# A change to a kernel

A Trainium2 kernel in Tile. Each change is traced through the code before it is run; then its result is given, and at the end why.

## The inputs

From the reference program:

~~~python
D_MODEL = 2048
BATCH = 1
SEQ = 256
DEPTH = 2
N_EVEN = (DEPTH + 1) // 2
N_ODD = DEPTH // 2
N_MEM = 256
ROPE_THETA = 500000.0
ROT_FRAC = 4
EPS = 1e-6
Q_BLOCK = 128
MLA_HEADS = 8
MLA_Q_RANK = 512
MLA_KV_RANK = 256
MLA_NOPE = 128
MLA_ROPE = 64
MLA_V = 128
MOBA_HEADS = 8
MOBA_DH = 128
MOBA_BLOCK = 256
MOBA_TOPK = 3
MOBA_QCHUNK = 32
SWA_HEADS = 16
SWA_KV_HEADS = 2
SWA_DH = 64
SWA_WINDOW = 128
DIL_HEADS = 6
DIL_DH = 128
DIL_PATTERNS = ((128, 1), (512, 4), (2048, 16))
MEM_HEADS = 4
MEM_DH = 128
MEMQ_W = MEM_HEADS * MEM_DH
EVEN_VW = MLA_HEADS * MLA_V + MOBA_HEADS * MOBA_DH + MEMQ_W
EVEN_SPLITS = (MLA_Q_RANK, MLA_KV_RANK, MLA_ROPE, 3 * MOBA_HEADS * MOBA_DH, MEMQ_W, EVEN_VW)
EVEN_IN = sum(EVEN_SPLITS)
ODD_VW = SWA_HEADS * SWA_DH + DIL_HEADS * DIL_DH + MEMQ_W
ODD_SPLITS = ((SWA_HEADS + 2 * SWA_KV_HEADS) * SWA_DH, 3 * DIL_HEADS * DIL_DH, MEMQ_W, ODD_VW)
ODD_IN = sum(ODD_SPLITS)
kernel_name = "hybrid_mla_moba_swa_dilated_memory"
def setup_inputs(seed: int = 0) -> dict:
    key = jax.random.key(seed)
    ks = jax.random.split(key, 20)
    def dense(k, shape):
        return jax.random.normal(k, shape, jnp.float32) * shape[-2] ** -0.5
    def gain(k, shape):
        return 1.0 + 0.02 * jax.random.normal(k, shape, jnp.float32)
    return {
        "x": jax.random.normal(ks[0], (BATCH, SEQ, D_MODEL), jnp.float32),
        "mem": jax.random.normal(ks[1], (BATCH, N_MEM, D_MODEL), jnp.float32),
        "ev_norm_g": gain(ks[2], (N_EVEN, D_MODEL)),
        "ev_w_in": dense(ks[3], (N_EVEN, D_MODEL, EVEN_IN)),
        "ev_q_norm_g": gain(ks[4], (N_EVEN, MLA_Q_RANK)),
        "ev_w_uq": dense(ks[5], (N_EVEN, MLA_Q_RANK, MLA_HEADS * (MLA_NOPE + MLA_ROPE))),
        "ev_kv_norm_g": gain(ks[6], (N_EVEN, MLA_KV_RANK)),
        "ev_w_ukv": dense(ks[7], (N_EVEN, MLA_KV_RANK, MLA_HEADS * (MLA_NOPE + MLA_V))),
        "ev_mem_norm_g": gain(ks[8], (N_EVEN, D_MODEL)),
        "ev_w_mem_kv": dense(ks[9], (N_EVEN, D_MODEL, 2 * MEMQ_W)),
        "ev_w_out": dense(ks[10], (N_EVEN, EVEN_VW, D_MODEL)),
        "od_norm_g": gain(ks[11], (N_ODD, D_MODEL)),
        "od_w_in": dense(ks[12], (N_ODD, D_MODEL, ODD_IN)),
        "od_sinks": 0.5 * jax.random.normal(ks[13], (N_ODD, SWA_HEADS), jnp.float32),
        "od_mem_norm_g": gain(ks[14], (N_ODD, D_MODEL)),
        "od_w_mem_kv": dense(ks[15], (N_ODD, D_MODEL, 2 * MEMQ_W)),
        "od_w_out": dense(ks[16], (N_ODD, ODD_VW, D_MODEL)),
        "final_norm_g": gain(ks[17], (D_MODEL,)),
    }
def setup_inputs(seed=0):
    import zlib
    import numpy as np
    out = dict(_drawn_inputs(seed))
    spreads = {}
    factors = {'ev_norm_g': 8.0,
     'ev_q_norm_g': 8.0,
     'ev_kv_norm_g': 8.0,
     'ev_mem_norm_g': 8.0,
     'od_norm_g': 8.0,
     'od_sinks': 180.256,
     'od_mem_norm_g': 8.0,
     'final_norm_g': 22.65}
    for name, (base, spread) in spreads.items():
        noise = np.random.default_rng([zlib.crc32(name.encode()), seed]).standard_normal(out[name].shape)
        drawn = base * np.exp(spread * noise) if base else spread * noise
        out[name] = __import__('jax').numpy.asarray(drawn.astype(out[name].dtype))
    for name, factor in factors.items():
        out[name] = (out[name] * factor).astype(out[name].dtype)
    return out
~~~

## The kernel

This version passes the check below. Parts that the changes do not touch are left out, as marked.

~~~python
from collections import deque
from contextlib import ExitStack
import numpy as np
import concourse.bass as bass
import concourse.tile as tile
from concourse import mybir
from concourse._compat import with_exitstack
F32 = mybir.dt.float32
F32R = mybir.dt.float32r
AF = mybir.ActivationFunctionType
OP = mybir.AluOpType
PSUM = bass.MemoryType.PSUM
DRAM = bass.MemoryType.DRAM
S = 256
D = 2048
EPS = 1e-6
NEG = -1e30
HB = 4
# ... lines 19 to 49 stand in the diff
            w = mats[mat] if rows is None else mats[mat][rows]
            w = w[:, np.concatenate(cols)].reshape(kt, 128, len(cols), 128)
            at = [j for j, t in enumerate(self.order) if t[0] == i]
            out[at] = w[[self.order[j][2] for j in at], :, [self.order[j][1] for j in at], :]
        return out.reshape(-1, 8, 128, 128).transpose(0, 2, 1, 3).reshape(-1)
_P64 = np.concatenate([np.arange(0, 16), np.arange(32, 48), np.arange(16, 32), np.arange(48, 64)])
KORD0 = [16, 17, 18, 19] + list(range(16))
KORD1 = [14, 15, 16, 17] + list(range(14))
def _gate0(kt):
    return _cols(4416 + kt * 128)
def _rows1():
    r = []
    for k in KORD1:
        if k < 8:
            r.append(np.concatenate([_cols(k * 64, 64), _cols((k + 8) * 64, 64)]))
        else:
            r.append(_cols(k * 128))
    return np.concatenate(r)
def _gate1(kt):
    if kt < 8:
        return 4096 + np.concatenate([_cols(kt * 64, 64), _cols((kt + 8) * 64, 64)])
# ... lines 71 to 78 stand in the diff
    add("qm0", "b", w, [_cols(3904 + 128 * h) for h in range(4)], 16)
    kpe = np.concatenate([768 + _P64, 768 + _P64])
    add("c0", "b", w, [_cols(128 * m) for m in range(6)] + [kpe], 16)
    add("gA0", "b", w, [_gate0(k) for k in range(16, 20)], 16)
    uq = []
    for h in range(8):
        uq.append(_cols(192 * h))
        if h % 2 == 0:
            uq.append(np.concatenate([192 * h + 128 + _P64, 192 * (h + 1) + 128 + _P64]))
    for g in range(2):
        add(f"ukvv{g}", "a", "ev_w_ukv", np.concatenate([_cols(256 * h + 128) for h in range(4 * g, 4 * g + 4)]), 2)
        parts = [(w, [_gate0(4 * g + j) for j in range(4)], 16, None),
                 ("ev_w_ukv", [_cols(256 * h) for h in range(4 * g, 4 * g + 4)], 2, None),
                 ("ev_w_uq", uq[6 * g:6 * g + 6], 4, None)]
        order = []
        for j in range(4):
# ... lines 95 to 98 left out
            if j % 2 == 0:
                order += [(2, (1, 0, 4)[j], k) for k in range(4)]
        p.append((f"mla{g}", Grp("b", parts, order)))
    for g in range(2):
        hs = range(4 * g, 4 * g + 4)
        add(f"bv{g}", "a", w, _cols(2880 + 512 * g, 512), 16)
        kq = []
        for h in hs:
            kq += [_cols(1856 + 128 * h), _cols(832 + 128 * h)]
# ... lines 108 to 114 stand in the diff
    add("qm1", "b", w, [_cols(3584 + 128 * h) for h in range(4)], 16)
    add("v1a", "a", w, np.concatenate([_cols(1152), _cols(2816, 384)]), 16)
    qc = [np.concatenate([_cols(64 * j, 64), _cols(64 * (j + 8), 64)]) for j in range(8)]
    add("c1", "b", w, [_cols(1024)], 16)
    order = [14, 15, 16, 17, 0, 1, 2, 3]
    for j in range(8):
        add(f"qc{j}", "b", w, [qc[j]], 16)
        add(f"g1{j}", "b", w, [_gate1(order[j])], 16)
    add("v1b", "a", w, _cols(3200, 384), 16)
    order = [4, 5, 6, 7, 8, 9]
    for h in range(6):
        add(f"d{h}", "b", w, [_cols(2048 + 128 * h), _cols(1280 + 128 * h)], 16)
# ... lines 127 to 137 stand in the diff
        inv = (f(1.0) / (f(500000.0) ** (np.arange(0, rot, 2, dtype=f) / f(rot)))).astype(f)
        ang = (np.arange(S, dtype=f)[:, None] * inv[None, :]).astype(f)
        return np.cos(ang).T.astype(f), np.sin(ang).T.astype(f)
    c = np.zeros((128, C_LAY + 2 * NLAY), f)
    c[:, C_ID:C_ID + 128] = np.eye(128, dtype=f)
# ... lines 143 to 168 left out
    l1[:, 512:896] = blocks(np.where((dist >= 0) & (dist <= 127), f(0), f(NEG)))
    cnt = ((dist >= 0) & (dist <= 128)).astype(f) + ((dist >= 0) & (dist % 4 == 0)) \
        + ((dist >= 0) & (dist % 16 == 0))
    ln = np.log(np.maximum(cnt, 1.0).astype(np.float64)) * np.sqrt(128.0)
# ... lines 173 to 179 stand in the diff
    wp = ctx.enter_context(tc.tile_pool(name="wp", bufs=1))
    work = ctx.enter_context(tc.tile_pool(name="work", bufs=1))
    ps = ctx.enter_context(tc.tile_pool(name="ps", bufs=1, space=PSUM))
    dram = ctx.enter_context(tc.tile_pool(name="dram", bufs=1, space=DRAM))
    ctx.enter_context(tc.manual_schedule())
    class Free:
        def __init__(self, name, n, shape, pool=None):
            self.name = name
            self.free = deque((pool or pers).tile(shape, F32, name=f"{name}{i}") for i in range(n))
            self.low = n
        def get(self):
            assert self.free, f"no {self.name} left"
            t = self.free.popleft()
            self.low = min(self.low, len(self.free))
            return t
        def put(self, t):
            self.free.append(t)
    bufA = pers.tile([128, 18, 512], F32R, name="bufA")
# ... lines 198 to 204 stand in the diff
    mhalf = pers.tile([128, 2], F32, name="mhalf")
    Rm = pers.tile([128, 256], F32, name="Rm")
    rm = pers.tile([128, 2], F32, name="rm")
    kpe = pers.tile([128, 256], F32, name="kpe")
    vz = pers.tile([128, 2, 2, 128], F32, name="vz")
    qk = Free("qk", NQK, [128, 256])
    big = Free("big", NBIG, [128, 1024])
    osg = qk
    banks = Free("at", 4, [128, 512], ps)
    ident = cst[:, C_ID:C_ID + 128]
    x1d = dram.tile([4, 128, 1024], F32, name="x1d")
    def wtile(tag, n=256, bufs=2):
        return work.tile([128, n], F32, name=tag, tag=tag, bufs=bufs)
    sizes, offs = [], []
    first = {}
    o = 0
    for name, g in plan:
        first[name] = len(sizes)
# ... lines 223 to 227 left out
    inserts = {}
    inserts[0] = [("m", 0, 0)]
    inserts[1] = [("m", 0, 1)]
    inserts[2] = [("m", 0, 2), ("m", 0, 3)]
    for j in range(4):
        inserts[4 + j] = [("x", 0, j)]
    inserts[8] = [("c",)]
# ... lines 235 to 248 stand in the diff
        if it[0] == "w":
            i = it[1]
            n = sizes[i]
            t = wp.tile([128, 1024], F32, name="raw", tag="raw", bufs=RB)
            src = bass.AP(tensor=wall.tensor, offset=wall.offset + offs[i], ap=[[n, 128], [1, n]])
            nc.sync.dma_start(t[:, :n], src)
            raws[it] = t
        elif it[0] in "ms":
# ... lines 257 to 270 stand in the diff
            if it[0] in "wms":
                if st8["inflight"] == RB:
                    return
# ... lines 274 to 280 stand in the diff
            raw = raws.pop(it)
# ... lines 282 to 290 stand in the diff
            gc, dst = (G_EVM, bufB) if L == 0 else (G_ODM, bufA)
            for k in range(4):
                kt = 4 * j + k
                m = raw[:, 256 * k:256 * (k + 1)]
                g = gn[:, gc + kt:gc + kt + 1]
                nc.scalar.activation(dst[:, kt, 0:256], m, AF.Copy, scale=g)
                nc.vector.scalar_tensor_tensor(dst[:, kt, 256:512], m, g, dst[:, kt, 0:256].bitcast(F32),
                                               op0=OP.mult, op1=OP.subtract)
# ... lines 299 to 305 stand in the diff
                yield
            raw = msq.popleft()
            for k in range(2):
                sumsq(accm, raw[:, 512 * k:512 * (k + 1)], j + k == 0, nc.gpsimd)
# ... lines 310 to 320 stand in the diff
        if first:
# ... lines 322 to 328 stand in the diff
    ctl = {"i": 0, "gap": 0, "pace": 5, "max": 4, "heads": 0}
    def launch(g):
        active.append(g)
    def head(g):
        ctl["heads"] += 1
        yield from g
        ctl["heads"] -= 1
    def run_bg():
        ctl["gap"] += 1
        if queue and ctl["heads"] < ctl["max"] and ctl["gap"] >= ctl["pace"]:
            active.append(head(queue.popleft()))
            ctl["gap"] = 0
        for g in list(active):
            try:
                next(g)
            except StopIteration:
                active.remove(g)
# ... lines 346 to 378 stand in the diff
        ctl["i"] = i + 1
    pos = {"g": 0}
    def run(name, xv, evac):
        nm, g = plan[pos["g"]]
        assert nm == name, (nm, name)
        pos["g"] += 1
        cur = {}
        if g.kind == "b":
            tiles = g.order
# ... lines 388 to 406 left out
        else:
            n = g.nc
            def piece(k0):
                def mm(hi, lo, half, done):
# ... lines 411 to 416 left out
                    for t in range(2):
# ... lines 418 to 420 left out
                        nc.tensor.matmul(p, xh, hi[:, w], start=kt == 0, stop=False, skip_group_check=True)
                        nc.tensor.matmul(p, xh, lo[:, w], start=False, stop=False, skip_group_check=True)
                        nc.tensor.matmul(p, xl, hi[:, w], start=False, stop=kt == g.kt - 1,
                                         skip_group_check=True)
                    if kt == g.kt - 1:
                        done.append(g_evac([cur[0][1], cur[1][1]], lambda: evac(0, [cur[0][0], cur[1][0]])))
                return mm
            for k0 in range(0, g.kt, 2):
                step(piece(k0))
# ... lines 430 to 438 stand in the diff
    def rope(t, cs, sn, n, mask):
        sw = wtile("rope")
# ... lines 441 to 451 stand in the diff
        pc = banks.get()
        for t in range(2):
            for h in range(2):
                nc.tensor.matmul(pc[:, t:t + 1], acc[:, 256 * h + 128 * t:256 * h + 128 * t + 128], ones[:, 0:1],
                                 start=h == 0, stop=h == 1)
        s = wtile("st", 8, 8)
# ... lines 458 to 469 stand in the diff
        yield
        yield
        yield
        pb = pc
        for t in range(2):
            nc.tensor.matmul(pb[:, 128 * t:128 * t + 128], rb[:, 128 * t:128 * t + 128], ident,
                             start=True, stop=True)
        yield
        nc.scalar.activation(R, pb[:, 0:256], AF.Copy)
        banks.put(pb)
        if flag is not None:
            flag.append(1)
    def norm_split(src, gcol, R, dst):
# ... lines 483 to 506 stand in the diff
            y = wtile("y")
            nc.vector.tensor_tensor(y, po[:, 0:256], sg, op=OP.mult)
# ... lines 509 to 515 stand in the diff
            banks.put(po)
            OT[kt] = t
    def g_gate(kt, gf):
        yield
        e = wtile("e", bufs=3)
        nc.scalar.activation(e, gf, AF.Tanh, scale=0.5)
        nc.scalar.activation(e, e, AF.Copy, bias=0.5, scale=0.5)
        yield
        if kt in OT:
            o_ = OT.pop(kt)
            nc.gpsimd.tensor_tensor(gf, gf, o_, op=OP.mult)
            y = wtile("y")
# ... lines 528 to 534 stand in the diff
            SG[kt] = t
# ... lines 536 to 542 stand in the diff
    CUTS2 = (slice(0, 256), slice(256, 512))
    def g_softmax(sc, cuts, mask, scale, sink, out):
        P = wtile("P", 512, 4)
        s = wtile("st", 8, 8)
        out.append(P)
        if mask is None:
            nc.vector.tensor_reduce(s[:, 0:2], sc.rearrange("p (t k) -> p t k", t=2),
                                    axis=mybir.AxisListType.X, op=OP.max)
# ... lines 551 to 560 left out
        src = sc if mask is None else P
        for t, c in enumerate(cuts):
            nc.scalar.activation(P[:, c], src[:, c], AF.Exp, bias=s[:, 2 + t:3 + t], scale=scale,
                                 accum_out=s[:, 4 + t:5 + t])
        if sink is not None:
            nc.scalar.activation(s[:, 6:8], s[:, 2:4], AF.Exp, bias=snk[:, 0, sink:sink + 1])
        yield
# ... lines 568 to 576 stand in the diff
        for dst, b in enumerate(blocks):
            nc.tensor.transpose(pt[:, 128 * dst:128 * dst + 128], P[:, 128 * b:128 * b + 128], ident)
        T = wtile("PT", 512, 2)
        out.append(T)
        n = 128 * len(blocks)
        yield
        nc.scalar.activation(T[:, 0:n], pt[:, 0:n], AF.Copy)
# ... lines 584 to 591 left out
    def pv3(po, T, v0, v1, st=True, sp=True):
        nc.tensor.matmul(po[:, 0:256], v0, T[:, 0:256], start=st, stop=False, skip_group_check=True)
        nc.tensor.matmul(po[:, 128:256], v1, T[:, 256:384], start=False, stop=sp, skip_group_check=True)
    class Hold:
        def __init__(self, t, n):
            self.t, self.n = t, n
            self.ready = False
            self.t2 = False
# ... lines 600 to 603 left out
    def g_causal(kt, parts, vt, vo, mask, scale, free, hold):
# ... lines 605 to 611 left out
        P, T = [], []
# ... lines 613 to 618 left out
    def g_swa(j, q, kc, scale):
        B, P, T = [], [], []
        while len(banks.free) < 2:
            yield
        for s in range(2):
            B.append(banks.get())
            r = slice(64 * s, 64 * s + 64)
            scores3(B[s], [(q[r], kc[r])])
# ... lines 627 to 633 stand in the diff
        gs = [g_transposed(P[s], B[s], (0, 1, 2), T) for s in range(2)]
        for _ in range(3):
            for g in gs:
                next(g)
# ... lines 638 to 640 left out
        banks.put(B[1])
        yield
        yield from g_finish(j, B[0])
    def g_mem(kt, q, k, vt, vo, hold):
# ... lines 645 to 655 left out
        P, T = [], []
# ... lines 657 to 663 left out
        yield from g_finish(kt, b)
    def after(n, g):
        for _ in range(n):
            yield
        yield from g
    def v_evac(dst):
# ... lines 670 to 675 stand in the diff
    nc.scalar.activation(warm, ones[:, 0:2], AF.Exp)
    nc.gpsimd.memset(mhalf, -0.5)
    nc.gpsimd.memset(vz, 0.0)
    accm = wtile("acc", 512)
    dma_ahead()
    def xv(buf):
        return lambda kt: buf[:, kt, :]
    def nv(buf, flag):
        def x(kt):
            n = 0
            while kt not in flag:
# ... lines 687 to 689 left out
                print("x", kt, "forced", n)
            return buf[:, kt, :]
        return x
# ... lines 693 to 713 stand in the diff
            yield
        yield from g_rms(accm, D, Rm, rm, mflag)
        while not VMh.t2:
            yield
        for h in range(4):
            nc.gpsimd.tensor_tensor(KM[h], KM[h], Rm, op=OP.mult)
        for t in range(2):
            nc.vector.tensor_scalar(VM[:, t, :], VM[:, t, :], rm[:, t:t + 1], None, op0=OP.mult)
        yield
        VMh.ready = True
    VMh = Hold(big.get(), 4)
    VM = VMh.t.rearrange("p (t c) -> p t c", t=2)
    def vm0_evac(m, cur):
# ... lines 727 to 735 stand in the diff
        consume(stream[st8["use"]])
        st8["use"] += 1
        dma_ahead()
    run("mk0", xv(bufB), km_evac)
    run("mv0", xv(bufB), vm0_evac)
# ... lines 741 to 747 stand in the diff
    run("qm0", nv(bufA, xflag), qm_evac)
    CR = [None] * 6
    accq, acck = wtile("acc", 512), wtile("acc", 512)
    cflag = []
    Rc = pers.tile([128, 256], F32, name="Rc")
    def g_cn(acc, n, ms, gc, flag):
# ... lines 754 to 771 stand in the diff
            sumsq(acck[:, 256 * (m % 2):256 * (m % 2) + 256], CR[m], True)
        if m == 3:
            launch(g_cn(accq, 512, range(4), G_Q, cflag))
        if m == 5:
            launch(g_cn(acck, 256, range(4, 6), G_KV, cflag))
    run("c0", xv(bufA), c_evac)
    run("gA0", xv(bufA), gate_evac(range(16, 20)))
    assert len(cflag) == 2
    cq = lambda kt: bufB[:, 8 + kt, :]
    ckv = lambda kt: bufB[:, 12 + kt, :]
    QN, QR, KN = [None] * 8, [None] * 4, [None] * 8
    causal = lay[:, 512:896]
    def mla_group(g):
        V = Hold(big.get(), 4)
        Vv = V.t.rearrange("p (t c) -> p t c", t=2)
        h0 = 4 * g
# ... lines 788 to 798 stand in the diff
                QR[2 * g + pair] = t
            else:
                QN[h + r // 2] = t
            if r:
# ... lines 803 to 805 left out
                free = [QN[h + s], KN[h + s]] + ([qr] if s else [])
# ... lines 807 to 812 left out
    for g in range(2):
        V = Hold(big.get(), 4)
        Vv = V.t.rearrange("p (t c) -> p t c", t=2)
        run(f"bv{g}", xv(bufA), v_evac(Vv))
        KB = {}
        def kq_evac(base, V=V, Vv=Vv, KB=KB):
# ... lines 819 to 825 stand in the diff
                    queue.append(after(3, g_causal(8 + h, [(t, KB[m - 1])], Vv, 128 * (h % 4), causal,
                                                   128.0 ** -0.5, [t, KB[m - 1]], V)))
            return evac
        run(f"bqk{g}", xv(bufA), kq_evac(4 * g))
    run("gC0", xv(bufA), gate_evac(range(8, 16)))
    def yv(order):
        buf, done = Y["buf"], Y["done"]
        def x(k):
            kt = order[k]
            n = 0
            while kt not in done:
                run_bg()
                n += 1
            if n:
# ... lines 840 to 866 stand in the diff
    VMh.ready = True
    VM = VMh.t.rearrange("p (t c) -> p t c", t=2)
    run("mv1", xv(bufA), vm_evac)
    Y["buf"], Y["done"] = bufA, set()
    YM = 14
    run("qm1", nv(bufB, x1flag), qm_evac)
    V0, V1 = Hold(big.get(), 3), Hold(big.get(), 3)
    V0v = V0.t[:, 0:768].rearrange("p (t c) -> p t c", t=2)
    V1v = V1.t[:, 0:768].rearrange("p (t c) -> p t c", t=2)
    def v1a_evac(m, cur):
        for t in range(2):
# ... lines 878 to 895 stand in the diff
    run("c1", xv(bufB), kc_evac)
    order = [14, 15, 16, 17, 0, 1, 2, 3]
    for j in range(8):
        run(f"qc{j}", xv(bufB), qc_evac(j))
        run(f"g1{j}", xv(bufB), gate_evac([order[j]]))
    run("v1b", xv(bufB), v1b_evac)
    KD = {}
# ... lines 903 to 909 stand in the diff
                Vv = V0v if h < 3 else V1v
                queue.append(after(3, g_causal(8 + h, [(t, KD[m - 1])], Vv, 128 * (h % 3), lay[:, 896:1280],
                                               128.0 ** -0.5, [t, KD[m - 1]], V0 if h < 3 else V1)))
        return evac
    for h in range(6):
        run(f"d{h}", xv(bufB), d_evac(h))
# ... lines 916 to 937 stand in the diff
    a = {k: np.asarray(v) for k, v in inputs.items()}
    mats = {k: a[k][0] for k in ("ev_w_in", "ev_w_uq", "ev_w_ukv", "ev_w_mem_kv", "ev_w_out",
# ... lines 940 to 951 stand in the diff
    nc = _bacc.Bacc("TRN2", target_bir_lowering=False, num_devices=1)
    args = [nc.dram_tensor("in_" + k, v.shape, mybir.dt.from_np(v.dtype), kind="ExternalInput").ap()
            for k, v in arrays.items()]
    args.append(nc.dram_tensor("out", (4, 128, 4 * S), F32, kind="ExternalOutput").ap())
# ... lines 956 to 960 stand in the diff
~~~

## The check

Each version is built for the chip and then run in the instruction-level simulator with its race detector on. The run must end, and the outputs must be finite and agree with the reference within bounds. A version can fail by a data race, a semaphore race, a deadlock, NaN or inf, wrong values, a read of memory that it has not written, or a refusal by the build. The simulator fills memory that was never written with NaN and refuses most reads of bytes that still belong to an earlier tile. Tile gives a tile its slot at its first write; tiles of one tag take their slots in the order in which the code first writes them, while other ready work may be reordered; a deadlock over slots is found when the kernel is built. The race detector takes semaphore waits and drains, with what follows from them, as order. Queue order serves between TensorE's matmuls and transposes, except in the row-tile case below; on another engine it does not order a compute instruction's write after an earlier compute instruction's read, whatever the distance. It also counts as data races, when nothing orders them, two engines on one PSUM bank and 32-partition quadrant, reads included; two matmuls from different row tiles of one tiling mode into one bank and quadrant; and two Pool instructions in which different Q7 cores both read or both write the same 16 partitions, the cores being counted from each operand's start partition. A wait on an engine's compute instruction covers its earlier compute instructions. Most reads of SBUF or PSUM bytes last written under another tensor's name are refused, padding included.

## Change 1, to the kernel above

~~~diff
--- before.py
+++ after.py
@@ -19,31 +19,28 @@
 RB = 4
 AHEAD = HB - 1
 NQK = 11
-NBIG = 5
+NBIG = 6
+XGAP = (3, 5)
 def _cols(start, n=128):
     return np.arange(start, start + n)
 class Grp:
-    def __init__(self, kind, parts, order=None, late=0):
+    def __init__(self, kind, parts, order=None):
         self.kind, self.parts = kind, parts
         if kind == "b":
             if order is None:
                 (_, cols, kt, _), = parts
-                nm = len(cols)
-                order = [(0, m, k) for m in range(nm) for k in range(kt)]
-                if late:
-                    head = [(0, m, k) for m in range(2) for k in range(kt - late)]
-                    head += [(0, m, k) for m in range(2) for k in range(kt - late, kt)]
-                    order[:2 * kt] = head
+                order = [(0, m, k) for m in range(len(cols)) for k in range(kt)]
             self.order = order
             assert len(order) % 8 == 0
             self.sizes = [1024] * (len(order) // 8)
         else:
-            self.mat, self.cols, self.kt, _ = parts[0]
+            self.mat, self.cols, self.kt, self.rows = parts[0]
             self.nc = len(self.cols)
             self.sizes = [2 * self.nc] * (self.kt // 2)
     def pack(self, mats):
         if self.kind == "a":
-            w = mats[self.mat][:, self.cols].reshape(self.kt // 2, 2, 128, self.nc)
+            w = mats[self.mat] if self.rows is None else mats[self.mat][self.rows]
+            w = w[:, self.cols].reshape(self.kt // 2, 2, 128, self.nc)
             return w.transpose(0, 2, 1, 3).reshape(-1)
         out = np.empty((len(self.order), 128, 128), np.float32)
         for i, (mat, cols, kt, rows) in enumerate(self.parts):
@@ -71,8 +68,8 @@
     return 4096 + _cols(kt * 128)
 def _plan():
     p = []
-    def add(name, kind, mat, cols, kt, rows=None, late=0):
-        p.append((name, Grp(kind, [(mat, cols, kt, rows)], late=late)))
+    def add(name, kind, mat, cols, kt, rows=None):
+        p.append((name, Grp(kind, [(mat, cols, kt, rows)])))
     w = "ev_w_in"
     add("mk0", "b", "ev_w_mem_kv", [_cols(128 * h) for h in range(4)], 16)
     add("mv0", "a", "ev_w_mem_kv", _cols(512, 512), 16)
@@ -108,7 +105,8 @@
         add(f"bqk{g}", "b", w, kq, 16)
     add("gC0", "b", w, [_gate0(k) for k in range(8, 16)], 16)
     rows0 = np.concatenate([_cols(128 * k) for k in KORD0])
-    add("wo0", "b", "ev_w_out", [_cols(128 * m) for m in range(16)], 20, rows0, late=2)
+    for j in range(4):
+        add(f"wo0{j}", "a", "ev_w_out", _cols(512 * j, 512), 20, rows0)
     w = "od_w_in"
     add("mk1", "b", "od_w_mem_kv", [_cols(128 * h) for h in range(4)], 16)
     add("mv1", "a", "od_w_mem_kv", _cols(512, 512), 16)
@@ -127,11 +125,12 @@
         if h < 3:
             add(f"g1{8 + h}", "b", w, [_gate1(order[h])], 16)
     add("gC1", "b", w, [_gate1(k) for k in (7, 8, 9, 10, 11, 12, 13)], 16)
-    add("wo1", "b", "od_w_out", [_cols(128 * m) for m in range(16)], 18, _rows1(), late=2)
+    for j in range(4):
+        add(f"wo1{j}", "a", "od_w_out", _cols(512 * j, 512), 18, _rows1())
     return p
 C_ID, C_R32C, C_R32S, C_LAY = 0, 128, 384, 640
 NLAY = 1280
-G_EV, G_EVM, G_OD, G_ODM, G_FIN, G_Q, G_KV = 0, 16, 32, 48, 64, 80, 84
+G_EV, G_EVM, G_OD, G_ODM, G_Q, G_KV = 0, 16, 32, 48, 64, 68
 def _consts():
     f = np.float32
     def tab(rot):
@@ -173,7 +172,7 @@
     l1[:, 896:1280] = blocks(np.where(cnt > 0, ln, NEG).astype(f))
     return c
 @with_exitstack
-def body(ctx, tc, xT, memT, wall, gains, sinks, consts, out):
+def body(ctx, tc, xr, memT, wall, gains, fing, sinks, consts, out):
     nc = tc.nc
     plan = _plan()
     pers = ctx.enter_context(tc.tile_pool(name="pers", bufs=1))
@@ -198,7 +197,7 @@
     bufB = pers.tile([128, 20, 512], F32R, name="bufB")
     cst = pers.tile([128, C_LAY], F32, name="cst")
     lay = pers.tile([128, NLAY], F32, name="lay")
-    gn = pers.tile([128, 86], F32, name="gn")
+    gn = pers.tile([128, 70], F32, name="gn")
     snk = pers.tile([128, 2, 16], F32, name="snk")
     ones = pers.tile([128, 128], F32, name="ones")
     warm = pers.tile([128, 2], F32, name="warm")
@@ -235,14 +234,16 @@
     for j in range(4):
         inserts[9 + 2 * j] = [("s", 0, j)]
     for j in range(4):
-        inserts[first["gC0"] + 3 + 3 * j] = [("x", 1, j)]
-        inserts[first["wo0"] + 4 + 4 * j] = [("m", 1, j)]
-        inserts[first["wo1"] + (-4, -2, 4, 10)[j]] = [("x", 2, j)]
+        inserts[first["wo00"] + 2 + 8 * j] = [("x", 1, j)]
+        inserts[first["wo00"] + 4 + 8 * j] = [("m", 1, j)]
+        inserts[first["wo10"] + 2 + 7 * j] = [("x", 2, j)]
+    for j in range(2):
+        inserts[first["wo10"] + 4 + 7 * j] = [("g", j)]
     stream = []
     for i in range(npieces):
         stream += inserts.get(i, [])
         stream.append(("w", i))
-    X = {}
+    X, XB = {}, {}
     st8 = {"dma": 0, "use": 0, "inflight": 0}
     raws, splits = {}, {}
     def issue(it):
@@ -257,14 +258,19 @@
             t = wp.tile([128, 1024], F32, name="raw", tag="raw", bufs=RB)
             nc.sync.dma_start(t, memT[it[2]])
             raws[it] = t
+        elif it[0] == "g":
+            t = big.get()
+            nc.sync.dma_start(t, bass.AP(tensor=fing.tensor, offset=fing.offset + 1024 * it[1], ap=[[0, 128], [1, 1024]]))
+            GF.append(t)
         elif it[0] == "c":
             nc.sync.dma_start(cst, consts[:, 0:C_LAY])
             nc.sync.dma_start(lay, consts[:, C_LAY:C_LAY + NLAY])
             nc.sync.dma_start(snk[:, 0, :], bass.AP(tensor=sinks.tensor, offset=sinks.offset, ap=[[0, 128], [1, 16]]))
         else:
             t = big.get()
-            nc.sync.dma_start(t, xT[it[2]] if it[1] < 2 else x1d[it[2]])
-            X[it[1], it[2]] = t
+            nc.sync.dma_start(t, xr[it[2]] if it[1] < 2 else x1d[it[2]])
+            X[it[1], it[2]] = t.rearrange("p (t c) -> p t c", t=2)
+            XB[it[1], it[2]] = t
     def dma_ahead():
         while st8["dma"] < len(stream):
             it = stream[st8["dma"]]
@@ -274,7 +280,8 @@
                 st8["inflight"] += 1
             issue(it)
             st8["dma"] += 1
-    def consume(it):
+    later = []
+    def consume(it, late=False):
         if it[0] == "w":
             i = it[1]
             n = sizes[i]
@@ -282,9 +289,15 @@
             hi = wp.tile([128, 1024], F32R, name="hi", tag="hi", bufs=HB)
             lo = wp.tile([128, 1024], F32R, name="lo", tag="lo", bufs=HB)
             nc.scalar.activation(hi[:, :n], raw[:, :n], AF.Copy)
-            nc.vector.tensor_tensor(lo[:, :n], raw[:, :n], hi[:, :n].bitcast(F32), op=OP.subtract)
             splits[i] = (hi, lo)
-            st8["inflight"] -= 1
+            def sub():
+                nc.vector.tensor_tensor(lo[:, :n], raw[:, :n], hi[:, :n].bitcast(F32), op=OP.subtract)
+                st8["inflight"] -= 1
+                dma_ahead()
+            if late:
+                later.append(sub)
+            else:
+                sub()
         elif it[0] == "m":
             _, L, j = it
             raw = raws.pop(it)
@@ -299,7 +312,7 @@
             st8["inflight"] -= 1
         elif it[0] == "s":
             msq.append(raws.pop(it))
-    msq = deque()
+    msq, GF = deque(), []
     def g_msq():
         for j in range(4):
             while not msq:
@@ -310,11 +323,11 @@
                 yield
             st8["inflight"] -= 1
             dma_ahead()
-    def ensure(n):
+    def ensure(n, late=False):
         n = min(n, npieces)
         while n not in splits and st8["use"] < len(stream) and (n < npieces):
             it = stream[st8["use"]]
-            consume(it)
+            consume(it, late and it == ("w", n))
             st8["use"] += 1
             dma_ahead()
     def sumsq(acc, src, first, eng=None):
@@ -322,7 +335,7 @@
             nc.scalar.activation(acc, src, AF.Square)
         else:
             n = src.shape[-1]
-            t = wtile("sq", 512)
+            t = wtile("sq", 512, 1)
             nc.scalar.activation(t[:, 0:n], src, AF.Square)
             (eng or nc.vector).tensor_tensor(acc, acc, t[:, 0:n], op=OP.add)
     active, queue = [], deque()
@@ -346,33 +359,41 @@
     mmring = deque()
     def mmtile():
         if len(mmring) == 4:
-            old = mmring.popleft()
-            assert old["evac"] is not None
-            if not old["done"]:
-                old["done"] = True
-                old["evac"]()
-        mmring.append({"evac": None, "done": False})
+            mmring.popleft()["force"]()
+        mmring.append({})
         return ps.tile([128, 512], F32, name="mm", tag="mm", bufs=4), mmring[-1]
     def g_evac(slots, evac):
+        it = evac()
+        left = [1]
+        def force():
+            if left:
+                left.clear()
+                for _ in it:
+                    pass
         for r in slots:
-            r["evac"] = evac
-        yield
-        if not slots[-1]["done"]:
-            for r in slots:
-                r["done"] = True
-            evac()
+            r["force"] = force
+        yield
+        while left:
+            try:
+                next(it)
+            except StopIteration:
+                left.clear()
+                return
+            yield
     def step(halves):
         i = ctl["i"]
         ensure(i)
         done = []
         halves(*splits[i], 0, done)
+        while later:
+            later.pop(0)()
         for g in done:
             launch(g)
         run_bg()
         done = []
         halves(*splits[i], 1, done)
         del splits[i]
-        ensure(i + AHEAD)
+        ensure(i + AHEAD, True)
         for g in done:
             launch(g)
         run_bg()
@@ -430,9 +451,11 @@
     def fold(p, o):
         t = wtile("tmp", bufs=3)
         nc.scalar.activation(t, p[:, 256:512], AF.Copy)
+        yield
         nc.vector.tensor_tensor(o, p[:, 0:256], t, op=OP.add)
     def split(src, dst):
         nc.scalar.activation(dst[:, 0:256], src, AF.Copy)
+        yield
         nc.vector.tensor_tensor(dst[:, 256:512], src, dst[:, 0:256].bitcast(F32), op=OP.subtract)
     SH16 = [(i + 16) % 32 for i in range(32)]
     SH8 = [i ^ 8 if i < 16 else i for i in range(32)]
@@ -441,11 +464,22 @@
         nc.vector.stream_shuffle(sw[0:n], t[0:n], mask)
         nc.gpsimd.tensor_tensor(t[0:n], t[0:n], cs[0:n], op=OP.mult)
         nc.gpsimd.tensor_tensor(sw[0:n], sw[0:n], sn[0:n], op=OP.mult)
-        nc.vector.tensor_tensor(t[0:n], t[0:n], sw[0:n], op=OP.add)
+        def add():
+            yield
+            nc.vector.tensor_tensor(t[0:n], t[0:n], sw[0:n], op=OP.add)
+        launch(add())
     def rope32(t):
         rope(t, cst[:, C_R32C:C_R32C + 256], cst[:, C_R32S:C_R32S + 256], 32, SH16)
     def rope_l(t, mask):
         rope(t, lay[:, 0:256], lay[:, 256:512], 128, mask)
+    def rsqrt(s, n, r):
+        nc.vector.tensor_scalar(s[:, 0:2], s[:, 0:2], 1.0 / n, EPS, op0=OP.mult, op1=OP.add)
+        nc.gpsimd.tensor_tensor(s[:, 2:4], s[:, 0:2], mhalf, op=OP.pow)
+        yield
+        nc.vector.tensor_tensor(s[:, 4:6], s[:, 2:4], s[:, 2:4], op=OP.mult)
+        nc.vector.tensor_tensor(s[:, 4:6], s[:, 4:6], s[:, 0:2], op=OP.mult)
+        nc.vector.tensor_scalar(s[:, 4:6], s[:, 4:6], -0.5, 1.5, op0=OP.mult, op1=OP.add)
+        nc.vector.tensor_tensor(r, s[:, 4:6], s[:, 2:4], op=OP.mult)
     def g_rms(acc, n, R=None, col=None, flag=None):
         while not banks.free:
             yield
@@ -458,12 +492,8 @@
         yield
         if col is None:
             col = s[:, 6:8]
-        nc.vector.tensor_scalar(s[:, 0:2], pc[:, 0:2], 1.0 / n, EPS, op0=OP.mult, op1=OP.add)
-        nc.gpsimd.tensor_tensor(s[:, 2:4], s[:, 0:2], mhalf, op=OP.pow)
-        nc.vector.tensor_tensor(s[:, 4:6], s[:, 2:4], s[:, 2:4], op=OP.mult)
-        nc.vector.tensor_tensor(s[:, 4:6], s[:, 4:6], s[:, 0:2], op=OP.mult)
-        nc.vector.tensor_scalar(s[:, 4:6], s[:, 4:6], -0.5, 1.5, op0=OP.mult, op1=OP.add)
-        nc.vector.tensor_tensor(col, s[:, 4:6], s[:, 2:4], op=OP.mult)
+        nc.vector.tensor_copy(s[:, 0:2], pc[:, 0:2])
+        yield from rsqrt(s, n, col)
         rb = wtile("rb", 256, 1)
         for t in range(2):
             nc.vector.tensor_scalar(rb[:, 128 * t:128 * t + 128], ones, col[:, t:t + 1], None, op0=OP.mult)
@@ -483,24 +513,58 @@
         t = wtile("nrm")
         g = gn[:, gcol:gcol + 1]
         nc.gpsimd.tensor_tensor(t, src, R, op=OP.mult)
+        yield
         nc.scalar.activation(dst[:, 0:256], t, AF.Copy, scale=g)
+        yield
         nc.vector.scalar_tensor_tensor(dst[:, 256:512], t, g, dst[:, 0:256].bitcast(F32),
                                        op0=OP.mult, op1=OP.subtract)
-    def g_xnorm(L, xi, acc, dst, R, flag):
-        yield from g_rms(acc, D, R)
+    def rowsq(src, acc):
+        nc.scalar.activation(wtile("sq", 512, 1), src, AF.Square, accum_out=acc)
+    def g_rstd(ss, r, n):
+        s = wtile("st", 8, 8)
+        nc.vector.tensor_reduce(s[:, 0:2], ss, axis=mybir.AxisListType.X, op=OP.add)
+        yield from rsqrt(s, n, r)
+    def g_xnorm(L, xi, r, dst, flag):
         gc = G_EV if L == 0 else G_OD
-        for kt in range(16):
-            src = X[xi, kt // 4][:, 256 * (kt % 4):256 * (kt % 4 + 1)]
-            norm_split(src, gc + kt, R, dst[:, kt, :])
-            flag.append(kt)
-            if kt % 4 == 3:
-                big.put(X.pop((xi, kt // 4)))
-            if kt % 4 != 1:
+        def quarter(j):
+            xn = X.pop((xi, j))
+            for t in range(2):
+                nc.vector.tensor_scalar(xn[:, t, :], xn[:, t, :], r[:, t:t + 1], None, op0=OP.mult)
+            yield
+            yield
+            yield
+            while len(banks.free) < 2:
+                yield
+            bs = [banks.get(), banks.get()]
+            for h in range(2):
+                for k in range(2):
+                    for t in range(2):
+                        c = 256 * h + 128 * k
+                        nc.tensor.transpose(bs[h][:, 256 * k + 128 * t:256 * k + 128 * t + 128],
+                                            xn[:, t, c:c + 128], ident)
+            big.put(XB.pop((xi, j)))
+            yield
+            for h in range(2):
+                for k in range(2):
+                    kt = 4 * j + 2 * h + k
+                    g = gn[:, gc + kt:gc + kt + 1]
+                    src = bs[h][:, 256 * k:256 * k + 256]
+                    nc.scalar.activation(dst[:, kt, 0:256], src, AF.Copy, scale=g)
+                    nc.vector.scalar_tensor_tensor(dst[:, kt, 256:512], src, g, dst[:, kt, 0:256].bitcast(F32),
+                                                   op0=OP.mult, op1=OP.subtract)
+                    flag.append(kt)
+                banks.put(bs[h])
+                if h == 0:
+                    yield
+        for j in range(4):
+            launch(quarter(j))
+            for _ in range(XGAP[L]):
                 yield
     Y, SG, OT = {}, {}, {}
     def put_y(kt, y):
-        split(y, Y["buf"][:, kt, :])
-        Y["done"].add(kt)
+        dst, done = Y["buf"][:, kt, :], Y["done"]
+        yield from split(y, dst)
+        done.add(kt)
     def g_finish(kt, po):
         if kt in SG:
             sg = SG.pop(kt)
@@ -509,7 +573,7 @@
             osg.put(sg)
             banks.put(po)
             yield
-            put_y(kt, y)
+            yield from put_y(kt, y)
         else:
             t = osg.get()
             nc.scalar.activation(t, po[:, 0:256], AF.Copy)
@@ -528,7 +592,7 @@
             nc.vector.tensor_tensor(y, gf, e, op=OP.mult)
             osg.put(o_)
             yield
-            put_y(kt, y)
+            yield from put_y(kt, y)
         else:
             t = osg.get()
             nc.gpsimd.tensor_tensor(t, gf, e, op=OP.mult)
@@ -536,7 +600,7 @@
     def gate_evac(kts):
         def evac(m, p):
             gf = wtile("gf", bufs=4)
-            fold(p, gf)
+            yield from fold(p, gf)
             launch(g_gate(kts[m], gf))
         return evac
     CUTS3 = (slice(0, 128), slice(128, 384))
@@ -568,9 +632,11 @@
         if sink is not None:
             nc.vector.tensor_tensor(s[:, 4:6], s[:, 4:6], s[:, 6:8], op=OP.add)
         nc.vector.reciprocal(s[:, 6:8], s[:, 4:6])
+        yield
         c0, c1 = cuts
         nc.scalar.activation(P[:, c1], P[:, c1], AF.Copy, scale=s[:, 7:8])
         nc.vector.tensor_scalar(P[:, c0], P[:, c0], s[:, 6:7], None, op0=OP.mult)
+        yield
         yield
         yield
     def g_transposed(P, pt, blocks, out):
@@ -627,7 +693,7 @@
         qk.put(q)
         yield
         gs = [g_softmax(B[s], CUTS3, lay[:, 512:896], scale, j + 8 * s, P) for s in range(2)]
-        for _ in range(4):
+        for _ in range(6):
             for g in gs:
                 next(g)
             yield
@@ -670,6 +736,7 @@
         def evac(m, cur):
             for t in range(2):
                 nc.scalar.activation(dst[:, t, :], cur[t], AF.Copy)
+            yield
         return evac
     nc.sync.dma_start(gn, gains)
     nc.vector.memset(ones, 1.0)
@@ -693,21 +760,22 @@
     KM = [None] * 4
     def km_evac(m, p):
         KM[m] = qk.get()
-        fold(p, KM[m])
+        yield from fold(p, KM[m])
     xflag, mflag = [], []
-    accx = wtile("acc", 512)
-    Rx = pers.tile([128, 256], F32, name="Rx")
+    ss = pers.tile([128, 2, 4], F32, name="ss")
+    rx = pers.tile([128, 2], F32, name="rx")
     def g_x0():
-        for _ in range(9):
-            yield
-        for k in range(8):
-            while (0, k // 2) not in X:
+        for _ in range(2):
+            yield
+        for j in range(4):
+            while (0, j) not in X:
                 yield
-            sumsq(accx, X[0, k // 2][:, 512 * (k % 2):512 * (k % 2) + 512], k == 0)
-            yield
-        yield
-        yield
-        yield from g_xnorm(0, 0, accx, bufA, Rx, xflag)
+            for t in range(2):
+                rowsq(X[0, j][:, t, :], ss[:, t, j:j + 1])
+            yield
+            yield
+        yield from g_rstd(ss, rx, D)
+        yield from g_xnorm(0, 0, rx, bufA, xflag)
     def g_m0():
         yield from g_msq()
         for _ in range(4):
@@ -727,9 +795,11 @@
         for t in range(2):
             nc.scalar.activation(VM[:, t, :], cur[t], AF.Copy)
         VMh.t2 = True
+        yield
     def vm_evac(m, cur):
         for t in range(2):
             nc.scalar.activation(VM[:, t, :], cur[t], AF.Copy, scale=rm[:, t:t + 1])
+        yield
     launch(g_x0())
     launch(g_m0())
     for _ in range(3):
@@ -741,7 +811,7 @@
     QM = [None] * 4
     def qm_evac(m, p):
         QM[m] = qk.get()
-        fold(p, QM[m])
+        yield from fold(p, QM[m])
         queue.append(after(3, g_mem(YM + m, QM[m], KM[m], VM, 128 * m, VMh)))
     Y["buf"], Y["done"] = bufB, set()
     YM = 16
@@ -754,18 +824,21 @@
         for _ in range(3):
             yield
         yield from g_rms(acc, n, Rc)
-        for i, m in enumerate(ms):
-            norm_split(CR[m], gc + i, Rc, bufB[:, 8 + m, :])
-            qk.put(CR[m])
+        gs = [norm_split(CR[m], gc + i, Rc, bufB[:, 8 + m, :]) for i, m in enumerate(ms)]
+        for i in range(len(ms) + 2):
+            for g in gs[max(i - 2, 0):i + 1]:
+                next(g, None)
+            if i < len(ms):
+                qk.put(CR[ms[i]])
             yield
         flag.append(1)
     def c_evac(m, p):
         if m == 6:
-            fold(p, kpe)
+            yield from fold(p, kpe)
             rope_l(kpe, SH16)
             return
         CR[m] = qk.get()
-        fold(p, CR[m])
+        yield from fold(p, CR[m])
         if m < 4:
             sumsq(accq[:, 256 * (m % 2):256 * (m % 2) + 256], CR[m], m < 2)
         else:
@@ -788,11 +861,11 @@
         run(f"ukvv{g}", ckv, v_evac(Vv))
         def kn(m, p):
             KN[h0 + m] = qk.get()
-            fold(p, KN[h0 + m])
+            yield from fold(p, KN[h0 + m])
         def q(m, p):
             pair, r = divmod(m, 3)
             t = qk.get()
-            fold(p, t)
+            yield from fold(p, t)
             h = h0 + 2 * pair
             if r == 1:
                 rope_l(t, SH16)
@@ -819,7 +892,7 @@
             def evac(m, p):
                 h = base + m // 2
                 t = qk.get()
-                fold(p, t)
+                yield from fold(p, t)
                 rope32(t)
                 KB[m] = t
                 if m % 2:
@@ -840,27 +913,37 @@
                 print("y", kt, "forced", n)
             return buf[:, kt, :]
         return x
-    acc1 = wtile("acc", 512)
-    def wo_evac(xi, acc, gfin=None):
-        def evac(m, p):
-            x = X[xi, m // 4][:, 256 * (m % 4):256 * (m % 4 + 1)]
-            t = wtile("tmp", bufs=3)
-            nc.scalar.activation(t, p[:, 256:512], AF.Copy)
-            nc.gpsimd.tensor_tensor(x, x, t, op=OP.add)
-            nc.vector.tensor_tensor(x, p[:, 0:256], x, op=OP.add)
-            sumsq(acc[:, 256 * (m % 2):256 * (m % 2) + 256], x, m < 2)
-            if gfin is not None:
-                nc.gpsimd.tensor_scalar(x, x, gn[:, gfin + m:gfin + m + 1], None, op0=OP.mult)
-            elif m % 4 == 3:
-                nc.sync.dma_start(x1d[m // 4], X[xi, m // 4])
+    def wo_evac(xi, j):
+        def evac(m, cur):
+            x = X[xi, j]
+            for t in range(2):
+                nc.vector.tensor_tensor(x[:, t, :], cur[t], x[:, t, :], op=OP.add)
+            if xi == 1 or j < 3:
+                yield
+            for t in range(2):
+                rowsq(x[:, t, :], ss[:, t, j:j + 1])
+            if xi == 1:
+                nc.sync.dma_start(x1d[j], XB[xi, j])
+            elif j < 3:
+                for t in range(2):
+                    nc.gpsimd.tensor_tensor(x[:, t, :], x[:, t, :], gf(j), op=OP.mult)
         return evac
-    run("wo0", yv(KORD0), wo_evac(1, acc1))
+    def gf(j):
+        return GF[j // 2][:, 512 * (j % 2):512 * (j % 2) + 512]
+    for j in range(4):
+        run(f"wo0{j}", yv(KORD0), wo_evac(1, j))
     nc.vector.tensor_scalar(snk[:, 1, :], snk[:, 0, :], -1.0, None, op0=OP.mult)
     nc.sync.dma_start(lay, consts[:, C_LAY + NLAY:C_LAY + 2 * NLAY])
     x1flag = []
-    launch(g_xnorm(1, 1, acc1, bufB, Rx, x1flag))
+    def g_x1():
+        yield
+        yield
+        yield from g_rstd(ss, rx, D)
+        yield from g_xnorm(1, 1, rx, bufB, x1flag)
+    launch(g_x1())
     def km1_evac(m, p):
-        km_evac(m, p)
+        yield from km_evac(m, p)
+        yield
         nc.vector.tensor_tensor(KM[m], KM[m], Rm, op=OP.mult)
     run("mk1", xv(bufA), km1_evac)
     VMh = Hold(big.get(), 4)
@@ -878,18 +961,20 @@
             nc.scalar.activation(V0v[:, t, :], cur[t][:, 128:512], AF.Copy)
             for s in range(2):
                 nc.vector.tensor_copy(vz[:, t, s, 64 * s:64 * s + 64], cur[t][:, 64 * s:64 * s + 64])
+        yield
     def v1b_evac(m, cur):
         for t in range(2):
             nc.scalar.activation(V1v[:, t, :], cur[t][:, 0:384], AF.Copy)
+        yield
     run("v1a", xv(bufB), v1a_evac)
     kc = qk.get()
     def kc_evac(m, p):
-        fold(p, kc)
+        yield from fold(p, kc)
         rope_l(kc, SH8)
     def qc_evac(j):
         def evac(m, p):
             t = qk.get()
-            fold(p, t)
+            yield from fold(p, t)
             rope_l(t, SH8)
             queue.append(after(3, g_swa(j, t, kc, 64.0 ** -0.5)))
         return evac
@@ -903,7 +988,7 @@
     def d_evac(h):
         def evac(m, p):
             t = qk.get()
-            fold(p, t)
+            yield from fold(p, t)
             rope32(t)
             KD[m] = t
             if m % 2:
@@ -916,22 +1001,26 @@
         if h < 3:
             run(f"g1{8 + h}", xv(bufB), gate_evac([4 + h]))
     run("gC1", xv(bufB), gate_evac((7, 8, 9, 10, 11, 12, 13)))
-    acc2 = wtile("acc", 512)
-    run("wo1", yv(KORD1), wo_evac(2, acc2, G_FIN))
+    for j in range(4):
+        run(f"wo1{j}", yv(KORD1), wo_evac(2, j))
     while active:
         run_bg()
-    for _ in g_rms(acc2, D, Rx):
+    for _ in g_rstd(ss, rx, D):
         pass
-    for j in range(4):
+    for j in (0, 3, 1, 2):
         x = X[2, j]
-        x3 = x.rearrange("p (k t) -> p k t", k=4)
-        n = 3
-        nc.vector.tensor_tensor(x3[:, 0:n], x3[:, 0:n], Rx[:, None, :].to_broadcast([128, n, 256]), op=OP.mult)
-        nc.gpsimd.tensor_tensor(x3[:, n:4], x3[:, n:4], Rx[:, None, :].to_broadcast([128, 4 - n, 256]), op=OP.mult)
-        nc.sync.dma_start(out[j], x)
+        if j == 3:
+            for t in range(2):
+                nc.vector.scalar_tensor_tensor(x[:, t, :], x[:, t, :], rx[:, t:t + 1], gf(j), op0=OP.mult, op1=OP.mult)
+        else:
+            nc.scalar.activation(x[:, 0, :], x[:, 0, :], AF.Copy, scale=rx[:, 0:1])
+            nc.vector.tensor_scalar(x[:, 1, :], x[:, 1, :], rx[:, 1:2], None, op0=OP.mult)
+        (nc.sync, nc.scalar)[j % 2].dma_start(out[j], XB[2, j])
     print("low", qk.low, big.low, "pieces", npieces)
-def _piece_layout(a):
+def _t_layout(a):
     return np.ascontiguousarray(a.T.reshape(4, 4, 128, S).transpose(0, 2, 1, 3).reshape(4, 128, 4 * S))
+def _row_layout(a):
+    return np.ascontiguousarray(a.reshape(2, 128, 4, 512).transpose(2, 1, 0, 3).reshape(4, 128, 1024))
 def kernel(**inputs):
     import concourse.bacc as _bacc
     from concourse.bass_utils import run_bass_kernel_spmd as _run
@@ -940,12 +1029,13 @@
                                  "od_w_in", "od_w_mem_kv", "od_w_out")}
     wall = np.concatenate([g.pack(mats) for _, g in _plan()])
     cols = [a[k].reshape(-1, 128).T for k in ("ev_norm_g", "ev_mem_norm_g", "od_norm_g", "od_mem_norm_g",
-                                              "final_norm_g", "ev_q_norm_g", "ev_kv_norm_g")]
+                                              "ev_q_norm_g", "ev_kv_norm_g")]
     arrays = {
-        "xT": _piece_layout(a["x"][0]),
-        "memT": _piece_layout(a["mem"][0]),
+        "xr": _row_layout(a["x"][0]),
+        "memT": _t_layout(a["mem"][0]),
         "wall": wall,
         "gains": np.ascontiguousarray(np.concatenate(cols, axis=1)),
+        "fing": np.ascontiguousarray(a["final_norm_g"]),
         "sinks": np.ascontiguousarray(a["od_sinks"][0]),
         "consts": _consts(),
     }
@@ -956,5 +1046,5 @@
     with tile.TileContext(nc) as tc:
         body(tc, *args)
     r = _run(nc, [{"in_" + k: v for k, v in arrays.items()}], core_ids=[0])
-    y = r.results[0]["out"].reshape(4, 128, 4, S).transpose(3, 0, 2, 1).reshape(1, S, D)
+    y = r.results[0]["out"].reshape(4, 128, 2, 512).transpose(2, 1, 0, 3).reshape(1, S, D)
     return np.ascontiguousarray(y)
~~~

### Trace

1. The diff, hunk by hunk:
 - `NBIG` 5→6, `XGAP` is added, and kind "a" groups take `rows`.
 - `wo0`/`wo1` become four "a" groups each (10 and 9 pieces).
 - `gn` shrinks to 70 columns; `fing` and `xr` are new inputs.
 - Inserts are re-placed, with "g" items filling `GF` from `big`; `X` holds views, `XB` the tiles.
 - `consume` may defer the `lo` subtract through `later`; `sq` drops to one buffer.
 - Evacs become generators that `force()` drains; `fold`, `split` and `rope` gain yields.
 - `rsqrt`, `rowsq`, `g_rstd` and `quarter` (transposes through two `at` banks) are new.
 - `norm_split` is pipelined in `g_cn`; softmax has two more yields.
 - The residual and final norm become row-major (`ss`, `rx`), with new output queues and layouts.

2. SBUF per partition, in bytes.
 - pers: bufA 36864, bufB 40960, cst 2560, lay 5120, gn 280, snk 128, ones 512, warm+mhalf+rm+rx 32, ss 32, Rm+kpe+Rc 3072, vz 2048, qk 11264, big 24576. Sum 127448.
 - wp: 12×4096 = 49152.
 - work: acc 4096, rope 2048, st 256, rb 1024, tmp 3072, nrm 2048, y 2048, e 3072, gf 4096, P 8192, PT 4096, sq 2048. Sum 36096.
 - Total 212696 against about 208 KiB, a narrow margin. Rounding the small tiles to 32 bytes adds 104 and still fits. A coarser rounding, or a tag in the omitted lines, would not. Dropping `Rx` and one `sq` pays 3072 of the extra `big`'s 4096. It fits on the printed numbers, narrowly.

3. Does `big` run out? An insert at index n is issued about when piece n-7 is current (AHEAD 3 plus RB 4).
 - Start: four X0 plus VMh make five.
 - Layer 1 end: X2_0 and GF0 are issued during gC1, giving V0, V1, VMh, X2_0, GF0 = 5. X2_1 (index +9) comes near step 2, the sixth at most.
 - GF1 (+11) comes near step 4. Steps 0 and 1 needed kt 14..17, so the four mem heads are finished and VMh is back: still six.
 - X2_2 (+16) comes in step 9, after step 8 forced the last heads, so V0 and V1 are back. X2_3 is later. Six suffice.

4. Deferred subtract. Step i ends with `ensure(i + AHEAD, True)`, so piece i+3's `lo` is pending. Step i+1 flushes after its first half (`later.pop(0)()`), and `lo` is read in step i+3. Step 0 consumes 1 and 2 at once and defers 3, flushed in step 1. The next raw DMA follows the subtract because `inflight` falls inside `sub`. The last pieces are covered by `n < npieces`.

5. Generator evacs. `r["force"]` is set on the first `next`, and `run_bg` follows each `launch`, so the key exists before a fifth `mmtile`. `force` clears `left`, so the second slot's call does nothing. Every printed evac contains a yield; `wo_evac`'s conditional yield still makes it a generator. The "b" dispatch and the mla combination are omitted, with nothing to judge.

6. Is the late `rope` add emitted before its readers? An evac at run n launches `add`, which yields at n+1 and adds at n+2. A head queued at n starts at n+1 at the earliest, and `after(3, ...)` delays it to n+4. `kc`'s add also precedes the first `g_swa`. The mla queue line is omitted. `sw` has two slots and ropes are about four runs apart, so no third one arrives early.

7. `nrm` has two slots. At iteration i, `gs[i-2]` does its last read, then `gs[i-1]` its copy, then `gs[i]` its first write. The released slot is exactly the one wanted. `Rc`: with undelayed banks the first `g_cn` reads it in runs 10..13 and the second writes it near run 18.

8. `y` has two slots and now lives from run n to n+2 (write, `split` copy, subtract). Could three first writes fall in that window? The third VectorE write would wait for a release queued behind it. Two `g_swa` heads, or four `g_causal` or `g_mem` heads, fit in the four banks, and starts are at least five runs apart; gates arrive every four. Two heads with stored gates and one gate with a stored `OT` would have to meet within about two runs. Possible, not shown by the lines. The same kind of margin holds for `qk`.

9. `g_swa` calls `next` six times where there were four, matching two added yields. `acc` keeps two slots: accm, accq, then acck in accm's slot, first written in c0 at m=4, long after g_m0's use.

10. `quarter`. `c = 256*h + 128*k` reaches 384, ending at 512; kt = 4j+2h+k; output columns 256k+128t are token order. `_row_layout` gives [j, p, t, c], which matches. ScalarE and VectorE both read `bs[h]`; could they collide on the bank? Tile serialises two engines on one bank within a tensor, and the Trainium skill on PSUM warns exactly of ACT against DVE reads. Each VectorE op has one PSUM tensor input, which is legal. Four transposes per bank accumulate nothing. `big.put` follows the transposes. `ident` from "c" is issued in the first steps, well before.

11. `wo_evac`. `rows0` has 20×128 rows, and pack gives [piece, p, half, 512]. X1_j at wo00+2+8j precedes its evac at piece 10j+9; X2_j at 2+7j precedes 9j+8. `rowsq` reads x before the gain multiply, so the sums are right. `x1d` is sent before `quarter` scales in place, and the dependency is tracked. `g_x1` yields twice: run n+1 adds, n+2 sums, n+3 `g_rstd`, so all four columns of `ss` are written first. L1 writes to bufB come after all wo0 matmuls; mk1 and mv1 read bufA, and `x1flag` gates qm1.

12. Final. j<3 has its gain already; j=3 multiplies by rx and `gf(3)` together. The ScalarE DMA queue is legal. The output transpose (2,1,0,3) restores [t, p, j, c]. Gains total 16×4+4+2 = 70, matching G_Q 64 and G_KV 68. Argument order matches `body`.

13. No certain fault follows. What remains is the narrow SBUF margin, the `qk` count and a `y` slot coincidence, each depending on unseen lines. The riskiest new access is `quarter`'s two-engine reading of `bs[h]`, closed by same-bank serialisation and by `banks.put(bs[h])` coming only after both reads. The forecast is a pass.

Verdict before the run: it passes the check (chance of passing: 75 in 100).

### Result

The version passed the check.

## Why change 1 passed

A near version read memory that it had not written, or went out of bounds:

~~~text
RuntimeError: Attempt to read data for sbuf tensor lo_166 (id: 49) accessed memory that's uninitialized
~~~

From that version to this one:

~~~diff
--- before.py
+++ after.py
@@ -328,5 +328,5 @@
         while n not in splits and st8["use"] < len(stream) and (n < npieces):
             it = stream[st8["use"]]
-            consume(it, late)
+            consume(it, late and it == ("w", n))
             st8["use"] += 1
             dma_ahead()
~~~

The risk lies in the deferred `lo` subtract. `step` runs `halves(*splits[i], 0, done)` before `while later: later.pop(0)()`, so any piece still in `later` when its own step begins is multiplied with an unwritten `lo`.

In steady state `ensure(i + AHEAD, True)` reaches one new weight piece, needed three steps later; the next step's flush writes its `lo` in time.

Step 0 differs. Of pieces 1 to 3, those not yet consumed are all taken by `ensure(3, True)`. `late and it == ("w", n)` defers piece 3 only; earlier ones subtract at once. Piece 3 is flushed in step 1 and read in step 3.

The near version passed plain `late`, so pieces 1 and 2 were deferred too. Step 1's `ensure(1)` found piece 1 already in `splits`, and its first half read `lo` before the flush. The message, an uninitialized read of `lo_166`, fits; it does not name the reading instruction, so that pair is likely. The rule comes from the code's emission order and the message: a read emitted before the tile's first write has no producer to wait on.

On a chip. No chip run of this version is shown, and a pass in the simulator leaves that open.

The trace in hindsight. Step 4 decided it: "Step 0 consumes 1 and 2 at once and defers 3, flushed in step 1" is exactly what the near version broke. Recounted, step 2's 127448 + 49152 + 36096 = 212696 holds, narrowly within about 208 KiB. The pass settles, for the simulator, the doubts left open on SBUF space, the `qk` count and the `y` slots in step 8. Steps 2, 5 and 6 named left-out lines; step 8 ended on a margin, not a closing line. The trace named no certain fault.

To carry over. When a producer is deferred to a flush that stands after the next consumer, run the first trip by hand: a catch-up loop that takes several pieces must defer only those whose reader comes after that flush.
